# A change to a kernel

A Trainium2 kernel in raw Bass. Each change is traced through the code before it is run; then its result is given, and at the end why.

## The inputs

From the reference program:

~~~python
D_MODEL = 1024
BATCH = 1
SEQ = 256
DEPTH = 2
N_EVEN = (DEPTH + 1) // 2
N_ODD = DEPTH // 2
MLA_HEADS = 8
MLA_Q_RANK = 384
MLA_KV_RANK = 256
MLA_NOPE = 64
MLA_ROPE = 32
MLA_V = 64
MLA_QK = MLA_NOPE + MLA_ROPE
Q_BLOCK = 128
RET_HEADS = 8
RET_DK = 64
RET_DV = 64
RET_CHUNK = 128
RET_DECAY_BASE = 5.0
GLA_HEADS = 4
GLA_DK = 128
GLA_DV = 256
GLA_GATE_RANK = 16
GLA_TAU = 16.0
GLA_CHUNK = 64
D_FF = 2816
CONV_W = 3
ROPE_THETA = 10000.0
EPS = 1e-6
EVEN_SPLIT = (MLA_Q_RANK, MLA_KV_RANK, MLA_ROPE,
              RET_HEADS * RET_DK, RET_HEADS * RET_DK, RET_HEADS * RET_DV, RET_HEADS * RET_DV)
EVEN_IN = MLA_Q_RANK + MLA_KV_RANK + MLA_ROPE + 2 * RET_HEADS * RET_DK + 2 * RET_HEADS * RET_DV
EVEN_OUT = MLA_HEADS * MLA_V + RET_HEADS * RET_DV
ODD_SPLIT = (GLA_HEADS * GLA_DK, GLA_HEADS * GLA_DK, GLA_HEADS * GLA_DV, GLA_HEADS * GLA_DV,
             GLA_GATE_RANK, GLA_GATE_RANK)
ODD_OUT = GLA_HEADS * GLA_DV
GRID_W = 64
CTX_LEN = 256
ATT_HEADS = 8
def setup_inputs(seed=0):
    out = dict(first_inputs(seed))
    for name, value in second_inputs(seed + 1).items():
        if name != "x":
            out[name + "_2"] = value
    return out
def setup_inputs(seed=0):
    import zlib
    import numpy as np
    out = dict(_drawn_inputs(seed))
    spreads = {}
    factors = {'mla_q_norm': 8.0,
     'mla_kv_norm': 8.0,
     'mla_q_head_norm': 8.0,
     'mla_k_head_norm': 8.0,
     'ret_out_norm': 4.107,
     'gla_b_gate_fwd': 3.365,
     'gla_b_gate_bwd': 3.527,
     'gla_out_norm': 3.943,
     'ffn_conv_b': 3.226,
     'norm1_g_2': 7.67,
     'norm2_g_2': 5.42,
     'conv_b_2': 64.0,
     'attn_sink_2': 8.0,
     'g_att_2': 8.0,
     'g_ml_2': 8.0,
     'b_router_2': 6.631,
     'final_g_2': 7.998}
    for name, (base, spread) in spreads.items():
        noise = np.random.default_rng([zlib.crc32(name.encode()), seed]).standard_normal(out[name].shape)
        drawn = base * np.exp(spread * noise) if base else spread * noise
        out[name] = jnp.asarray(drawn.astype(out[name].dtype))
    for name, factor in factors.items():
        out[name] = (out[name] * factor).astype(out[name].dtype)
    return out
~~~

## The kernel

This version passes the check below. Parts that the changes do not touch are left out, as marked.

~~~python
from collections import namedtuple
from contextlib import ExitStack
import numpy as np
import concourse.bass as bass
from concourse import mybir
from concourse.alu_op_type import AluOpType as ALU
ACT = mybir.ActivationFunctionType
AX = mybir.AxisListType
F32 = mybir.dt.float32
I32 = mybir.dt.int32
F32R = mybir.dt.float32r
P = 128
T = 256
TT = T // P
D = 1024
KD = D // P
F = 2816
KF = F // P
EPS = 1e-6
HUGE = 1e30
MH, MQK, MNOPE, MROPE, MV = 8, 96, 64, 32, 64
CQ, CKV = 384, 256
EVEN = dict(cq=0, ckv=384, kr=640, rq=672, rk=1184, rv=1696, rg=2208, end=2720)
ODD = dict(q=0, k=512, v=1024, r=2048, gf=3072, gb=3088, end=3104)
RH, RD = 8, 64
GH, GK, GV, GC, GR, TAU = 4, 128, 256, 64, 16, 16.0
AH, AG, AD = 8, 2, 64
LH, LK, LV = 4, 64, 128
CAP = 15.0
NE = 8
IN2 = dict(q=0, k=512, v=640, conv=768, mv=1280, o=1792, g=2304)
SLOTS = 6
HIS = 3
SLOT = 2048
CPE = KF + KF // 2
# ... lines 36 to 57 left out
Piece = namedtuple("Piece", "name at row0 row1 col0 col1")
NP = KF // 2
NM = 256
def size_of(piece):
    parts = piece if isinstance(piece, list) else [piece]
    return sum((p.row1 - p.row0) * (p.col1 - p.col0) for p in parts) // P
def laid_out(weights, piece):
    parts = piece if isinstance(piece, list) else [piece]
    tiles = [weights[p.name][p.at][p.row0:p.row1, p.col0:p.col1].reshape(-1, P, p.col1 - p.col0) for p in parts]
# ... lines 67 to 122 left out
        self.engine, self.sig, self.order, self.steps, self.told = engine, sig, sig(name), 0, {}
# ... lines 124 to 127 left out
    def tell(self, ins, name):
        ins.then_inc(self.sig(name), 1)
        self.told[name] = self.told.get(name, 0) + 1
        self.engine.wait_ge(self.sig(name), self.told[name])
    def wait(self, name, n):
        self.engine.wait_ge(self.sig(name), n)
def build(nc, A, out):
    ctx = ExitStack()
    with ctx:
# ... lines 137 to 139 left out
        def sig(name):
            if name not in sems:
                sems[name] = ctx.enter_context(nc.semaphore(name))
            return sems[name]
# ... lines 144 to 146 left out
        ring, ring_lo = sb_twice("ring", [P, SLOTS, SLOT])
        ring_hi = sb("ring_hi", [P, HIS, SLOT], F32R)
        res = sb("res", [P, 2, KD, T])
        h, h_lo = sb_twice("h", [P, 2, KD, T])
# ... lines 151 to 160 left out
        ps = ctx.enter_context(nc.psum_tensor("ps", [P, 8, 512], F32))
        def keep(name, n):
            return cst[:, CST[name]:CST[name] + n]
        def col(name, i):
            return cols[:, COLS[name] + i:COLS[name] + i + 1]
# ... lines 166 to 176 left out
        pe_ = area(areaA, 0, TT, EVEN["end"])
        qh = area(areaA, 5440, TT, MH, MQK)
        kv = area(areaA, 6976, TT, MH, 128)
# ... lines 180 to 195 left out
        po = area(areaA, 0, TT, ODD["end"])
# ... lines 197 to 223 left out
        h_hi = area(extra, 0, 2, KD, T)
# ... lines 225 to 237 left out
        sel8, before, slots, slot = (moe_const[:, a:b] for a, b in ((0, NE * P), (NE * P, NE * P + P),
                                                                    (NE * P + P, NE * P + 2 * P),
                                                                    (NE * P + 2 * P, NE * P + 2 * P + 2)))
# ... lines 241 to 254 left out
        chunks = []
        slot_loads = [0] * SLOTS
# ... lines 257 to 262 stand in the diff
            return [(sq, x, d) for sq in range(2 - l) for x in range(LH) for d in range(2)]
        Att = namedtuple("Att", "tag items keys nbuf scale dk")
# ... lines 265 to 274 left out
        def _(pe):
# ... lines 276 to 288 left out
            def chunk(src, n, pattern, **dims):
                i = len(chunks)
                assert n == size_of(src)
                view = ring[:, i % SLOTS, 0:n].rearrange(pattern, **dims)
                slot_loads[i % SLOTS] += 16
                chunks.append([src, ring[:, i % SLOTS, 0:n], None, slot_loads[i % SLOTS]])
# ... lines 295 to 308 stand in the diff
                chunks[-1][2] = (chunk_used, used[0])
# ... lines 310 to 313 left out
            def mm(o, l, r, start=True, stop=True):
                return pe.matmul(o, l, r, start=start, stop=stop, skip_group_check=True)
            def mm3(o, left, right, start, stop):
                mm(o, left(0), right(0), start, False)
                mm(o, left(0), right(1), False, False)
                return mm(o, left(1), right(0), False, stop)
            def sum_squares(tag, halves):
# ... lines 321 to 324 left out
                for k in range(KD):
                    m = mm(ps[:, u.bank, 0:n * T], ones, h[:, 0:n, k, :] if n > 1 else h[:, 0, k, :],
# ... lines 327 to 359 stand in the diff
                for t in tiles:
                    pe.wait_ge(sig("mix_ready"), MIXED[tag] + t + 1)
                    for g in range(2):
                        u = take(tag, "mixT", t, g)
                        for j in range(4):
                            f = 4 * g + j
# ... lines 366 to 372 stand in the diff
                    if halves == 1:
# ... lines 374 to 379 stand in the diff
                        release_with(u)
                    else:
# ... lines 382 to 387 stand in the diff
                        release_with(u)
                us = {}
# ... lines 390 to 474 left out
                filled[0] += n
# ... lines 476 to 483 stand in the diff
                for g, (a, n) in enumerate(((0, 3), (3, 2))):
# ... lines 485 to 552 left out
            transpose_mix("even", mix0, range(TT))
            out_project("even_out", ("w_out_even", 0), 1, 2 * (MIXED["even"] + TT))
# ... lines 555 to 569 stand in the diff
# ... lines 570 to 649 left out
# ... lines 650 to 681 stand in the diff
# ... lines 682 to 687 left out
                for t in both:
                    if t < 2 or l == 0:
                        u = take("aqT", l, t)
                        for j in range(4):
                            src = ro[:, t, j * P:(j + 1) * P] if t < 2 else p2[:, t, j * P:(j + 1) * P]
# ... lines 693 to 727 left out
                pe.wait_ge(sig("proj_act"), PROJ[f"mv{l}"])
                pe.wait_ge(sig("proj_dve"), PROJ[f"mv{l}"])
# ... lines 730 to 747 left out
                for n, (sq, x, d) in enumerate(steps):
# ... lines 749 to 752 left out
                    for t in range(TT):
                        tiles = [i for i, s in enumerate(STILES[sq])
# ... lines 755 to 760 left out
                tiles = both if l == 0 else xs
# ... lines 762 to 770 stand in the diff
# ... lines 771 to 901 left out
        def _(sp):
# ... lines 903 to 907 left out
            for n, (src, view, _, _) in enumerate(chunks):
                if n >= SLOTS:
                    sp.wait_ge(*chunks[n - SLOTS][2])
                end = at + P * size_of(src)
                sp.dma_start(view, A["stream"][at:end].rearrange("(p n) -> p n", p=P)).then_inc(slot_full[n % SLOTS], 16)
                at = end
            def load_expert(pair, n):
                e, c = divmod(n, CPE)
                slot = moe["plan"][n][0]
                sp.dma_start(ring[:, slot, :], A["experts"][pair * 2 + e, c, :, :]).then_inc(slot_full[slot], 16)
            for n in range(SLOTS):
                sp.wait_ge(*chunks[moe["chunk"] + n - SLOTS][2])
# ... lines 920 to 922 left out
            with sp.Fori(0, last) as i:
                for n in range(SLOTS, 2 * CPE + SLOTS):
                    sem, value, per = moe["plan"][n - SLOTS][2]
# ... lines 926 to 928 left out
            for n in range(SLOTS, 2 * CPE):
                sem, value, per = moe["plan"][n - SLOTS][2]
                sp.wait_ge(sem, last * per + value)
# ... lines 932 to 934 left out
# ... lines 935 to 940 stand in the diff
# ... lines 941 to 944 left out
            def split_hidden(n, src, hi, lo):
                pool.wait_ge(sig("ffn_val"), n + 1)
# ... lines 947 to 960 stand in the diff
            pool.dma_start(res[:, 1, :, :], A["ctxT"]).then_inc(sig("ctx_loaded"), 16)
# ... lines 962 to 967 stand in the diff
                for n, (sq, x, d) in enumerate(lsteps(l)):
                    pool.wait_ge(sig("lweights"), 16 * l + n + 1)
                    ns = len(STILES[sq])
# ... lines 971 to 977 stand in the diff
# ... lines 978 to 982 left out
            with pool.Fori(0, n_passes * (NE // 2)) as i:
                for e in range(2):
                    for j in range(NP):
                        n = e * NP + j
                        hi, lo = (v[:, 2 * j:2 * j + 2, :].rearrange("p a b -> p (a b)") for v in hid)
# ... lines 988 to 991 left out
                        pool.tensor_tensor(lo, mturn[:, n % 2, :], hi.bitcast(F32),
                                           ALU.subtract).then_inc(sig("moe_hidden"), 1)
# ... lines 994 to 996 left out
        def look(engine, *key):
            u = uses[key]
            engine.wait_ge(bank_full[u.bank], u.nth + 1)
            return u
        def free(lane, ins, u, name=None):
            ins.then_inc(bank_free[u.bank], 1)
# ... lines 1003 to 1011 stand in the diff
                        ins = copy(dst(t, a - c0, b - c0), ps[:, u.bank, 0:b - a])
                        free(lane, ins, u)
            lane.engine.sem_inc(sig(name), 1)
# ... lines 1015 to 1028 left out
        def _(act):
            L = Lane(act, sig, "act_step")
            def copy(dst, src):
                return act.activation(dst, src, ACT.Copy)
            def rstd(dst, src, n):
                L.step(act.activation(dst, src, ACT.Ln, bias=eps, scale=1.0 / n))
            def norm(tag, n, before):
                act.wait_ge(*before)
                L.tell(act.activation(h[:, 0:n, :, :], res[:, 0:n, :, :], ACT.Square), "squares_ready")
                u = look(act, "norm", tag)
                free(L, act.activation(temp[:, 0:n * T], ps[:, u.bank, 0:n * T], ACT.Ln, bias=eps, scale=1.0 / D), u)
                L.tell(act.activation(temp[:, 0:n * T], temp[:, 0:n * T], ACT.Exp, scale=-0.5), "rstd_ready")
# ... lines 1041 to 1056 left out
            def weights_hi(j):
                n = splits[j]
# ... lines 1059 to 1070 stand in the diff
                u = look(act, "modT", i)
# ... lines 1072 to 1086 left out
            L.wait("angle_ready", 1)
# ... lines 1088 to 1095 stand in the diff
                    L.step(act.activation(spare[:, 0:n], pe_[:, t, a:a + n], ACT.Square,
# ... lines 1097 to 1135 left out
                L.tell(act.activation(decay[:, x % 2, :, :], decay[:, x % 2, :, :], ACT.Exp), "ret_d")
# ... lines 1137 to 1160 stand in the diff
                    u = look(act, "gla_T", t, g)
# ... lines 1162 to 1190 left out
            L.wait("gla_sumsq", 1)
# ... lines 1192 to 1213 stand in the diff
                                           bias=cols[0:4, COLS["b_gates"] + 4 * l + g:COLS["b_gates"] + 4 * l + g + 1],
                                           scale=1.0 / CAP), u)
# ... lines 1216 to 1220 left out
                L.wait("proj_dve", PROJ[f"o{l}"])
# ... lines 1222 to 1245 left out
                L.wait("merge_sumsq", l + 1)
# ... lines 1247 to 1261 stand in the diff
                        if m >= 2:
# ... lines 1263 to 1271 left out
            def gathered(dst, half):
                act.activation(xexp[0][:, dst, 4 * half:4 * half + 4, :].rearrange("p k t -> p (k t)"), ps[:, 2, :],
                               ACT.Copy).then_inc(sig("xexp_hi"), 1)
            def turned(i, n):
                act.wait_ge(sig("moe_turn"), i * (2 * NP) + (n + 1))
                act.wait_ge(sig("moe_hidden"), i * (2 * NP) + (n + 1))
                act.activation(mturn[:, n % 2, :], ps[:, 3, 0:NM], ACT.Copy).then_inc(sig("moe_turned"), 1)
            def expert_hi(i, n):
                s, loaded, _ = moe["plan"][n]
                act.wait_ge(slot_full[s], i * moe["per_slot"][s] + loaded)
                sem, value, per = moe["plan"][n - HIS][2]
                act.wait_ge(sem, i * per + (value if n >= HIS else value - per))
                copy(ring_hi[:, (moe["split"] + n) % HIS, :], ring[:, s, :]).then_inc(sig("weights_hi"), 1)
# ... lines 1285 to 1290 left out
            for half in range(2):
                act.wait_ge(sig("gather_full"), half + 1)
# ... lines 1293 to 1318 left out
        def _(dve):
            L = Lane(dve, sig, "dve_step")
            S, TTN, TS, STT = L.step, dve.tensor_tensor, dve.tensor_scalar, dve.scalar_tensor_tensor
            def copy(dst, src):
                return dve.tensor_copy(dst, src)
# ... lines 1324 to 1326 left out
            def norm(n, gain, shift=None, name="h_ready", split=False):
                norms[0] += 1
                L.wait("rstd_ready", norms[0])
                for i in range(n * KD):
                    hf, k = divmod(i, KD)
                    if shift:
                        if k % 4 == 0:
                            S(TTN(h[:, hf, k:k + 4, :], res[:, hf, k:k + 4, :],
                                  bc(temp[:, hf * T:(hf + 1) * T], 1, [P, 4, T]), ALU.mult))
                        ins = TS(h[:, hf, k, :], h[:, hf, k, :], gain(hf, k), shift(hf, k), ALU.mult, ALU.add)
                    else:
                        ins = STT(out=h[:, hf, k, :], in0=res[:, hf, k, :], scalar=gain(hf, k),
                                  in1=temp[:, hf * T:(hf + 1) * T], op0=ALU.mult, op1=ALU.mult)
                    if split:
                        L.tell(ins, "h_raw")
                    else:
# ... lines 1343 to 1352 stand in the diff
                S(TTN(y1, x1, c, ALU.mult))
# ... lines 1354 to 1399 left out
            def mixT(tag, tiles, gain):
                for t in tiles:
                    for g in range(2):
# ... lines 1403 to 1410 stand in the diff
                                free(L, ins, u, "mixT_ready")
# ... lines 1412 to 1435 left out
            c1 = 6.28125
# ... lines 1437 to 1444 left out
            L.tell(TS(ang, ang, 3.141592, -3.141592, ALU.min, ALU.max), "angle_ready")
# ... lines 1446 to 1453 stand in the diff
                    v = pe_[:, t, a:a + n]
# ... lines 1455 to 1459 left out
            for t in range(TT):
                for g, (a, n) in enumerate(((0, 3), (3, 2))):
                    u = look(dve, "mla_cT", t, g)
                    for j in range(n):
                        gain = col("q_norm", j) if g == 0 else col("kv_norm", j)
# ... lines 1465 to 1530 left out
            for t in range(TT):
                v = mix0[:, t, 512:1024]
# ... lines 1533 to 1549 stand in the diff
# ... lines 1550 to 1554 left out
                for m in range(KF):
# ... lines 1556 to 1560 left out
                    L.tell(STT(out=y[:, 0:T - 1], in0=x[:, 1:T], scalar=w[2], in1=y[:, 0:T - 1],
# ... lines 1562 to 1580 stand in the diff
# ... lines 1581 to 1588 left out
            for i in range(4):
                L.wait("gla_kd", i + 1)
                L.wait("proj_act", PROJ["odd_in"])
# ... lines 1592 to 1632 left out
            for t in range(TT):
                v = po[:, t, 0:1024]
# ... lines 1635 to 1640 stand in the diff
# ... lines 1641 to 1644 left out
            for l in range(2):
                for j, name in ((1, "norm1"), (4, "norm2")):
                    g = cols[:, COLS[name] + 8 * l:COLS[name] + 8 * l + 8]
                    m = mods[:, l, 8 * j:8 * j + 8, :]
                    S(STT(out=m, in0=m, scalar=1.0, in1=bc(g, 2, [P, 8, 2]), op0=ALU.add, op1=ALU.mult))
# ... lines 1650 to 1661 stand in the diff
                    w = [col("conv_w2", 20 * l + 4 * i + c) for i in range(5)]
# ... lines 1663 to 1665 left out
                    for i, o in ((0, -2), (1, -1), (3, 1), (4, 2)):
# ... lines 1667 to 1669 left out
                        if i < 4:
# ... lines 1671 to 1678 stand in the diff
                look(dve, "gates", l, 3)
# ... lines 1680 to 1791 left out
                for t in tiles:
# ... lines 1793 to 1795 left out
# ... lines 1796 to 1804 stand in the diff
                        ins = STT(out=v, in0=ps[:, u.bank, hf * T:(hf + 1) * T], scalar=gated(l, 2, hf, m), in1=v,
# ... lines 1806 to 1808 left out
                        else:
# ... lines 1810 to 1829 stand in the diff
# ... lines 1830 to 1958 left out
    I = {k: _np.asarray(v) for k, v in inputs.items()}
# ... lines 1960 to 1992 left out
~~~

## The check

Each version is built for the chip and then run in the instruction-level simulator with its race detector on. The run must end, and the outputs must be finite and agree with the reference within bounds. A version can fail by a data race, a semaphore race, a deadlock, NaN or inf, wrong values, a read of memory that it has not written, or a refusal by the build. The simulator fills memory that was never written with NaN and refuses most reads of bytes that still belong to an earlier tile.

## Change 1, to the kernel above

~~~diff
--- before.py
+++ after.py
@@ -257,6 +257,7 @@
         splits = []
         used = [0]
         moe, ffn2_down = {}, []
+        first_split = {}
         block = ctx.enter_context(nc.Block())
         STILES = {0: [2, 3, 0, 1], 1: [2, 3]}
         def lsteps(l):
@@ -295,14 +296,13 @@
                 pe.wait_ge(slot_full[i % SLOTS], slot_loads[i % SLOTS])
                 return view
             def split_chunk(src, pattern, **dims):
-                i = len(chunks)
-                assert SLOT == size_of(src)
+                i, n = len(chunks), size_of(src)
                 slot_loads[i % SLOTS] += 16
-                chunks.append([src, ring[:, i % SLOTS, :], None, slot_loads[i % SLOTS]])
+                chunks.append([src, ring[:, i % SLOTS, 0:n], None, slot_loads[i % SLOTS]])
                 splits.append(i)
                 pe.wait_ge(sig("weights_lo"), len(splits))
-                return (ring_hi[:, (len(splits) - 1) % HIS, :].rearrange(pattern, **dims),
-                        ring_lo[:, i % SLOTS, :].rearrange(pattern, **dims))
+                return (ring_hi[:, (len(splits) - 1) % HIS, 0:n].rearrange(pattern, **dims),
+                        ring_lo[:, i % SLOTS, 0:n].rearrange(pattern, **dims))
             def release(ins):
                 ins.then_inc(chunk_used, 1)
                 used[0] += 1
@@ -327,33 +327,45 @@
                            k == 0, k == KD - 1)
                 full(m, u)
             norm_count = [0]
-            def project(tag, w, c0, c1, tiles):
+            hs = (h_hi, h_lo)
+            h_tiles = [0, 0]
+            def h_split(n):
+                h_tiles[:] = [h_tiles[1], h_tiles[1] + n * KD]
+            def wait_h(hf, k):
+                pe.wait_ge(sig("h_lo"), h_tiles[0] + hf * KD + k + 1)
+            def project(tag, w, c0, c1, tiles, first=False):
                 for j, a in enumerate(range(c0, c1, 512)):
                     b = min(a + 512, c1)
                     us = []
                     for half in range(2):
-                        v = chunk(Piece(*w, half * 512, (half + 1) * 512, a, b), 4 * (b - a), "p (k c) -> p k c", k=4)
+                        v = split_chunk(Piece(*w, half * 512, (half + 1) * 512, a, b), "p (k c) -> p k c", k=4)
                         for x, t in enumerate(tiles):
                             if half == 0:
                                 us.append(take(tag, j, t))
                             for k in range(4):
                                 kk = 4 * half + k
-                                m = mm(ps[:, us[x].bank, 0:b - a], h[:, t // 2, kk, (t % 2) * P:(t % 2) * P + P],
-                                       v[:, k, :], kk == 0, kk == KD - 1)
+                                if first and j == 0:
+                                    wait_h(t // 2, kk)
+                                m = mm3(ps[:, us[x].bank, 0:b - a],
+                                        lambda s: hs[s][:, t // 2, kk, (t % 2) * P:(t % 2) * P + P],
+                                        lambda s: v[s][:, k, :], kk == 0, kk == KD - 1)
                             if half == 1:
                                 full(m, us[x])
                         if half == 0:
                             release(m)
                     release_with(us[-1])
             def out_project(tag, w, halves, n):
-                pe.wait_ge(sig("mixT_ready"), n)
+                first_split[tag] = len(splits)
                 for c in range(4):
-                    v = chunk(Piece(*w, 0, D, c * 256, (c + 1) * 256), SLOT, "p (k c) -> p k c", k=8)
+                    v = split_chunk(Piece(*w, 0, D, c * 256, (c + 1) * 256), "p (k c) -> p k c", k=8)
                     for m2 in range(2):
                         u = take(tag, 2 * c + m2)
                         for k in range(KD):
-                            m = mm(ps[:, u.bank, 0:halves * T], v[:, k, m2 * P:(m2 + 1) * P],
-                                   h[:, 0:2, k, :] if halves > 1 else h[:, 0, k, :], k == 0, k == KD - 1)
+                            if c == 0 and m2 == 0 and k in (0, 4):
+                                pe.wait_ge(sig("mixT_ready"), n - (k == 0))
+                            m = mm3(ps[:, u.bank, 0:halves * T], lambda s: v[s][:, k, m2 * P:(m2 + 1) * P],
+                                    lambda s: hs[s][:, 0:2, k, :] if halves > 1 else hs[s][:, 0, k, :],
+                                    k == 0, k == KD - 1)
                         full(m, u)
                     release_with(u)
             def transpose_mix(tag, src, tiles):
@@ -366,7 +378,8 @@
                             m = pe.transpose(ps[:, u.bank, j * P:(j + 1) * P], src[:, t, f * P:(f + 1) * P], ident)
                         full(m, u)
             def ffn(tag, wa, wb, wd, halves, first_bank):
-                hs = (h_hi, h_lo)
+                first_split[tag] = len(splits)
+                h_split(halves)
                 for m0 in range(KF):
                     src = [Piece(*w, 0, D, c0 + m0 * P, c0 + (m0 + 1) * P) for w, c0 in (wa, wb)]
                     v = split_chunk(src, "p (k a c) -> p k a c", k=8, a=2)
@@ -374,6 +387,8 @@
                         u = take(tag, "up", m0, bank=m0 % 4)
                         for a in range(2):
                             for k in range(KD):
+                                if m0 == 0 and a == 0:
+                                    wait_h(0, k)
                                 m = mm3(ps[:, u.bank, a * T:(a + 1) * T], lambda s: v[s][:, k, a, :],
                                         lambda s: hs[s][:, 0, k, :], k == 0, k == KD - 1)
                         full(m, u)
@@ -382,6 +397,8 @@
                         for a in range(2):
                             u = take(tag, "up", m0, a, bank=2 * (m0 % 2) + a)
                             for k in range(KD):
+                                if m0 == 0 and a == 0:
+                                    wait_h(1, k)
                                 m = mm3(ps[:, u.bank, :], lambda s: v[s][:, k, a, :], lambda s: hs[s][:, 0:2, k, :],
                                         k == 0, k == KD - 1)
                             full(m, u)
@@ -476,8 +493,9 @@
             pe.wait_ge(sig("cond_ready"), 1)
             fill(FILL["start"])
             sum_squares("even", [0])
-            pe.wait_ge(sig("h_ready"), 1)
-            project("even_in", ("w_in_even", 0), 0, EVEN["end"], range(TT))
+            first_split["even_in"] = len(splits)
+            h_split(1)
+            project("even_in", ("w_in_even", 0), 0, EVEN["end"], range(TT), True)
             fill(FILL["latents"])
             for t in range(TT):
                 pe.wait_ge(sig("mla_c"), t + 1)
@@ -555,15 +573,14 @@
             def first_ffn(l):
                 fill(FILL[f"ffn{l}"])
                 sum_squares(f"ffn{l}", [0])
-                pe.wait_ge(sig("h_ready"), 2 + 2 * l)
-                pe.wait_ge(sig("h_lo"), KD * (l + 1))
                 up = ("ffn_w_up", l)
                 ffn(f"ffn{l}", (up, 0), (up, F), ("ffn_w_down", l), 1, 4)
             first_ffn(0)
             fill(FILL["odd"])
             sum_squares("odd", [0])
-            pe.wait_ge(sig("h_ready"), 3)
-            project("odd_in", ("w_in_odd", 0), 0, ODD["end"], range(TT))
+            first_split["odd_in"] = len(splits)
+            h_split(1)
+            project("odd_in", ("w_in_odd", 0), 0, ODD["end"], range(TT), True)
             pe.wait_ge(sig("proj_act"), PROJ["odd_in"])
             pe.wait_ge(sig("proj_dve"), PROJ["odd_in"])
             for t in range(TT):
@@ -650,32 +667,34 @@
             turn[1] = 8
             for l in range(2):
                 sum_squares(f"n1_{l}", [0, 1])
-                pe.wait_ge(sig("h_ready"), 5 + 2 * l)
                 w = ("w_in_2", l)
                 xs, both = range(TT), range(4)
-                project(f"q{l}", w, 0, 512, both if l == 0 else xs)
-                project(f"kv{l}", w, 512, 768, both)
+                first_split[f"in{l}"] = len(splits)
+                h_split(2)
+                project(f"q{l}", w, 0, 512, both if l == 0 else xs, True)
+                project(f"kv{l}", w, 512, 768, both, l == 1)
                 for c in range(2):
-                    v = chunk(Piece(*w, 0, D, 768 + c * 256, 768 + (c + 1) * 256), SLOT, "p (k c) -> p k c", k=8)
+                    v = split_chunk(Piece(*w, 0, D, 768 + c * 256, 768 + (c + 1) * 256), "p (k c) -> p k c", k=8)
                     for m2 in range(2):
                         u = take("conv", l, 2 * c + m2)
                         for k in range(KD):
                             if l == 0 or c == 1:
-                                m = mm(ps[:, u.bank, :], v[:, k, m2 * P:(m2 + 1) * P], h[:, :, k, :],
-                                       k == 0, k == KD - 1)
+                                m = mm3(ps[:, u.bank, :], lambda s: v[s][:, k, m2 * P:(m2 + 1) * P],
+                                        lambda s: hs[s][:, :, k, :], k == 0, k == KD - 1)
                             else:
-                                m = mm(ps[:, u.bank, 0:T], v[:, k, m2 * P:(m2 + 1) * P], h[:, 0, k, :],
-                                       k == 0, k == KD - 1)
+                                m = mm3(ps[:, u.bank, 0:T], lambda s: v[s][:, k, m2 * P:(m2 + 1) * P],
+                                        lambda s: hs[s][:, 0, k, :], k == 0, k == KD - 1)
                         full(m, u)
                     release_with(u)
                 project(f"mv{l}", w, 1280, 1792, both)
                 project(f"o{l}", w, 1792, 2304, both if l == 0 else xs)
-                v = chunk(Piece(*w, 0, D, 2304, 2320), 128, "p (k c) -> p k c", k=8)
+                v = split_chunk(Piece(*w, 0, D, 2304, 2320), "p (k c) -> p k c", k=8)
                 u = take("gT", l)
                 for t in both:
                     for k in range(KD):
-                        m = mm(ps[:, u.bank, 16 * t:16 * t + 16], h[:, t // 2, k, (t % 2) * P:(t % 2) * P + P],
-                               v[:, k, :], k == 0, k == KD - 1)
+                        m = mm3(ps[:, u.bank, 16 * t:16 * t + 16],
+                                lambda s: hs[s][:, t // 2, k, (t % 2) * P:(t % 2) * P + P],
+                                lambda s: v[s][:, k, :], k == 0, k == KD - 1)
                 full(m, u)
                 release_with(u)
                 pe.wait_ge(sig("gT"), l + 1)
@@ -762,9 +781,9 @@
                 transpose_mix(f"mix{l}", mix2, tiles)
                 out_project(f"out{l}", ("w_out_2", l), 2 if l == 0 else 1, 2 * (MIXED[f"mix{l}"] + len(tiles)))
                 sum_squares(f"n2_{l}", [0, 1] if l == 0 else [0])
-                pe.wait_ge(sig("h_ready"), 6 + 2 * l)
-                if l == 0:
-                    pe.wait_ge(sig("h_lo"), 4 * KD)
+                if l == 1:
+                    pe.wait_ge(sig("h_ready"), 8)
+                else:
                     ffn("ffn2", (("ffn_w1_2", 0), 0), (("ffn_w3_2", 0), 0), ("ffn_w2_2", 0), 2, 4)
             us = []
             for t in range(TT):
@@ -935,6 +954,15 @@
         def _(pool):
             C = A["consts"]
             pool.dma_start(posi, A["pos"]).then_inc(sig("pos_loaded"), 16)
+            rested = [0]
+            def h_rest(n):
+                for i in range(n * KD):
+                    hf, k = divmod(i, KD)
+                    pool.wait_ge(sig("h_hi"), rested[0] + i + 1)
+                    pool.tensor_tensor(h_lo[:, hf, k, :], h[:, hf, k, :], h_hi[:, hf, k, :].bitcast(F32),
+                                       ALU.subtract).then_inc(sig("h_lo"), 1)
+                rested[0] += n * KD
+            h_rest(1)
             pool.wait_ge(sig("mla_qT"), 4)
             pool.dma_start(areaA[:, 5440:6464], C[:, CST["relp"]:CST["relp"] + 1024]).then_inc(sig("rel_loaded"), 16)
             pool.wait_ge(sig("residual"), 1)
@@ -947,14 +975,10 @@
                 pool.tensor_tensor(hi, src, ones[:, 0:1].broadcast_to([P, hi.shape[-1]]), ALU.mult).then_inc(sig("hidden_hi"), 1)
                 pool.wait_ge(sig("hidden_hi"), n + 1)
                 pool.tensor_tensor(lo, src, hi.bitcast(F32), ALU.subtract).then_inc(sig("hidden_ready"), 1)
-            def h_rest(n, first):
-                for i in range(n * KD):
-                    hf, k = divmod(i, KD)
-                    pool.wait_ge(sig("h_hi"), first + i + 1)
-                    pool.tensor_tensor(h_lo[:, hf, k, :], h[:, hf, k, :], h_hi[:, hf, k, :].bitcast(F32),
-                                       ALU.subtract).then_inc(sig("h_lo"), 1)
             for l in range(2):
-                h_rest(1, KD * l)
+                if l:
+                    h_rest(1)
+                h_rest(1)
                 for m in range(KF):
                     split_hidden(KF * l + m, fval[:, m % 2, :], g1[0][:, m, :], g1[1][:, m, :])
             pool.wait_ge(sig("mod_done"), 1)
@@ -962,6 +986,7 @@
             pool.wait_ge(sig("residual"), 4)
             pool.dma_start(areaB[:, 5120:5632], C[:, CST["wmask"]:CST["wmask"] + 512]).then_inc(sig("wmask"), 16)
             for l in range(2):
+                h_rest(2)
                 pool.wait_ge(sig("att_done"), l + 1)
                 pool.dma_start(areaB[:, 2048:3072], C[:, CST["lmask"]:CST["lmask"] + 1024]).then_inc(sig("lmask"), 16)
                 pool.wait_ge(sig("lmask"), 16 * (l + 1))
@@ -971,7 +996,7 @@
                     own = lp[n % 2][:, ns - 2:ns, :]
                     pool.tensor_tensor(own, own, lmask[:, d, :, :], ALU.mult).then_inc(sig("lp"), 1)
                 if l == 0:
-                    h_rest(2, 2 * KD)
+                    h_rest(2)
                     for m in range(KF):
                         if m >= 4:
                             pool.wait_ge(*chunks[ffn2_down[0] + (m - 4) // 2][2])
@@ -1003,9 +1028,10 @@
             lane.engine.wait_ge(bank_free[u.bank], u.nth + 1)
             if name:
                 lane.engine.sem_inc(sig(name), 1)
-        def evacuate(lane, copy, tag, c0, c1, tiles, mine, dst, name):
+        def evacuate(lane, copy, ahead, first, last, tag, c0, c1, tiles, mine, dst, name):
             for j, a in enumerate(range(c0, c1, 512)):
                 b = min(a + 512, c1)
+                ahead(min(first + 2 * j + 4, last))
                 for t in tiles:
                     if t % 2 == mine:
                         u = look(lane.engine, tag, j, t)
@@ -1059,12 +1085,28 @@
                 act.wait_ge(slot_full[n % SLOTS], chunks[n][3])
                 if j >= HIS:
                     act.wait_ge(*chunks[splits[j - HIS]][2])
-                L.tell(copy(ring_hi[:, j % HIS, :], ring[:, n % SLOTS, :]), "weights_hi")
-            def h_rounded(n, first):
+                size = size_of(chunks[n][0])
+                L.tell(copy(ring_hi[:, j % HIS, 0:size], ring[:, n % SLOTS, 0:size]), "weights_hi")
+            his, rounded = [0], [0]
+            def hi_upto(n):
+                while his[0] < n:
+                    weights_hi(his[0])
+                    his[0] += 1
+            def h_rounded(n):
                 for i in range(n * KD):
                     hf, k = divmod(i, KD)
-                    L.wait("h_raw", first + i + 1)
+                    L.wait("h_raw", rounded[0] + i + 1)
                     L.tell(copy(h_hi[:, hf, k, :], h[:, hf, k, :]), "h_hi")
+                rounded[0] += n * KD
+            def mixT_hi(tag, tiles, gain):
+                for t in tiles:
+                    for g in range(2):
+                        u = look(act, tag, "mixT", t, g)
+                        for j in range(4):
+                            f = 4 * g + j
+                            dst, src = h_hi[:, t // 2, f, (t % 2) * P:(t % 2 + 1) * P], ps[:, u.bank, j * P:(j + 1) * P]
+                            scale = 1.0 if gain(f) is None else gain(f)
+                            L.tell(act.activation(dst, src, ACT.Copy, scale=scale), "mixT_hi")
             filled = [0]
             def turned_mod(i):
                 l, c = divmod(i, MOD_PIECES // 2)
@@ -1088,8 +1130,11 @@
             L.step(act.activation(sin, ang, ACT.Sin))
             L.tell(act.activation(cos, ang, ACT.Sin, scale=0.5), "sin_ready")
             fill(FILL["start"])
+            j = first_split["even_in"]
+            hi_upto(j + 2)
             norm("even", 1, (sig("x_loaded"), 16))
-            evacuate(L, copy, "even_in", 0, EVEN["end"], range(TT), 0, lambda t, a, b: pe_[:, t, a:b], "proj_act")
+            h_rounded(1)
+            evacuate(L, copy, hi_upto, j, j + 12, "even_in", 0, EVEN["end"], range(TT), 0, lambda t, a, b: pe_[:, t, a:b], "proj_act")
             L.wait("proj_dve", PROJ["even_in"])
             for t in range(TT):
                 for i, (a, n) in enumerate(((0, CQ), (CQ, CKV))):
@@ -1137,24 +1182,31 @@
             L.wait("ret_sumsq", 1)
             rstd(stat[:, 0:16], stat[:, 0:16], RD)
             L.tell(act.activation(stat[:, 0:16], stat[:, 0:16], ACT.Exp, scale=-0.5), "ret_rstd")
+            def project_out(tag, mix, tiles, gain):
+                j = first_split[tag]
+                hi_upto(j + 2)
+                mixT_hi(mix, tiles, gain)
+                hi_upto(j + 4)
             fill(FILL["even_mix"])
+            project_out("even_out", "even", range(TT), lambda f: col("ret_g", f - 4) if f >= 4 else None)
             def ffn1(l):
                 fill(FILL[f"ffn{l}"])
-                j = l * CPE
-                weights_hi(j)
-                weights_hi(j + 1)
+                j = first_split[f"ffn{l}"]
+                hi_upto(j + 2)
                 norm(f"ffn{l}", 1, (sig("residual"), 1 + 2 * l))
-                h_rounded(1, KD * l)
+                h_rounded(1)
                 for m in range(CPE):
-                    if m + 2 < CPE:
-                        weights_hi(j + m + 2)
+                    hi_upto(j + min(m + 3, CPE))
                     if m < KF:
                         L.wait("conv1", KF * l + m + 1)
                         L.tell(act.activation(fsil[:, m % 2, 0:T], fconv[:, m % 2, 0:T], ACT.Silu), "silu1")
             ffn1(0)
             fill(FILL["odd"])
+            j = first_split["odd_in"]
+            hi_upto(j + 2)
             norm("odd", 1, (sig("residual"), 2))
-            evacuate(L, copy, "odd_in", 0, ODD["end"], range(TT), 0, lambda t, a, b: po[:, t, a:b], "proj_act")
+            h_rounded(1)
+            evacuate(L, copy, hi_upto, j, j + 14, "odd_in", 0, ODD["end"], range(TT), 0, lambda t, a, b: po[:, t, a:b], "proj_act")
             L.wait("proj_dve", PROJ["odd_in"])
             for t in range(TT):
                 for g in range(2):
@@ -1192,22 +1244,27 @@
             rstd(stat[:, 0:8], stat[:, 0:8], GV)
             L.tell(act.activation(stat[:, 0:8], stat[:, 0:8], ACT.Exp, scale=-0.5), "gla_rstd")
             fill(FILL["odd_mix"])
+            project_out("odd_out", "odd", range(TT), lambda f: col("gla_g", f))
             ffn1(1)
             turned_mod(MOD_PIECES - 1)
             act.sem_inc(sig("mod_done"), 1)
             for l in range(2):
                 if l == 0:
                     L.wait("ctx_loaded", 16)
+                j = first_split[f"in{l}"]
+                hi_upto(j + 2)
                 norm(f"n1_{l}", 2, (sig("residual"), 4 + 2 * l))
+                h_rounded(2)
                 before, after = in_stages(l)
-                for tag, a, b, tiles, dst in before:
-                    evacuate(L, copy, tag, a, b, tiles, 0, dst, "proj_act")
+                for i, (tag, a, b, tiles, dst) in enumerate(before):
+                    evacuate(L, copy, hi_upto, j + 2 * i, j + 11, tag, a, b, tiles, 0, dst, "proj_act")
                 for c in range(4):
+                    hi_upto(j + 7 + c // 2)
                     L.wait("conv2", 4 * l + c + 1)
                     v = conv[:, c, :] if l == 0 or c >= 2 else conv[:, c, 0:T]
                     L.tell(act.activation(v, v, ACT.Silu), "conv_done")
-                for tag, a, b, tiles, dst in after:
-                    evacuate(L, copy, tag, a, b, tiles, 0, dst, "proj_act")
+                for i, (tag, a, b, tiles, dst) in enumerate(after):
+                    evacuate(L, copy, hi_upto, j + 6 + 2 * i, j + 11, tag, a, b, tiles, 0, dst, "proj_act")
                 for g in range(4):
                     u = look(act, "gates", l, g)
                     free(L, act.activation(gates[0:4, g, :], ps[0:4, u.bank, :], ACT.Tanh,
@@ -1247,15 +1304,15 @@
                 rstd(stat[:, 0:16], stat[:, 0:16], LV)
                 rstd(stat[:, 16:20], stat[:, 16:20], 512)
                 L.tell(act.activation(stat[:, 0:20], stat[:, 0:20], ACT.Exp, scale=-0.5), "merge_rstd")
+                project_out(f"out{l}", f"mix{l}", range(4) if l == 0 else range(TT),
+                            lambda f: col("g_att", 4 * l + f) if f < 4 else col("g_ml", 4 * l + f - 4))
                 if l == 0:
-                    weights_hi(2 * CPE)
-                    weights_hi(2 * CPE + 1)
+                    hi_upto(first_split["ffn2"] + 2)
                 norm(f"n2_{l}", 2 - l, (sig("residual"), 5 + 2 * l))
                 if l == 0:
-                    h_rounded(2, 2 * KD)
+                    h_rounded(2)
                     for m in range(CPE):
-                        if m + 2 < CPE:
-                            weights_hi(2 * CPE + m + 2)
+                        hi_upto(first_split["ffn2"] + min(m + 3, CPE))
                         if m >= KF:
                             continue
                         u = look(act, "ffn2", "up", m, 0)
@@ -1343,10 +1400,15 @@
                         S(ins)
                 dve.sem_inc(sig(name), 1)
             def weights_lo(j):
-                s = splits[j] % SLOTS
+                s, n = splits[j] % SLOTS, size_of(chunks[splits[j]][0])
                 L.wait("weights_hi", j + 1)
-                L.tell(TTN(ring_lo[:, s, :], ring[:, s, :], ring_hi[:, j % HIS, :].bitcast(F32), ALU.subtract),
+                L.tell(TTN(ring_lo[:, s, 0:n], ring[:, s, 0:n], ring_hi[:, j % HIS, 0:n].bitcast(F32), ALU.subtract),
                        "weights_lo")
+            los, turned = [0], [0]
+            def lo_upto(n):
+                while los[0] < n:
+                    weights_lo(los[0])
+                    los[0] += 1
             def rope(x1, x2, y1, y2, c, s, t1, t2):
                 S(TTN(t1, x1, s, ALU.mult))
                 S(TTN(t2, x2, s, ALU.mult))
@@ -1403,8 +1465,16 @@
                         u = look(dve, tag, "mixT", t, g)
                         for j in range(4):
                             f = 4 * g + j
-                            dst, src = h[:, t // 2, f, (t % 2) * P:(t % 2 + 1) * P], ps[:, u.bank, j * P:(j + 1) * P]
-                            ins = copy(dst, src) if gain(f) is None else TS(dst, src, gain(f), None, ALU.mult)
+                            at = (slice(None), t // 2, f, slice((t % 2) * P, (t % 2 + 1) * P))
+                            src, hi = ps[:, u.bank, j * P:(j + 1) * P], h_hi[at].bitcast(F32)
+                            if j == 0:
+                                turned[0] += 4
+                                L.wait("mixT_hi", turned[0])
+                            if gain(f) is None:
+                                ins = TTN(h_lo[at], src, hi, ALU.subtract)
+                            else:
+                                ins = STT(out=h_lo[at], in0=src, scalar=gain(f), in1=hi, op0=ALU.mult,
+                                          op1=ALU.subtract)
                             if j < 3:
                                 S(ins)
                             else:
@@ -1446,8 +1516,10 @@
             L.wait("sin_ready", 1)
             S(TTN(cos, cos, cos, ALU.mult))
             S(TS(cos, cos, -2.0, 1.0, ALU.mult, ALU.add))
-            norm(1, lambda hf, k: col("mix_even", k))
-            evacuate(L, copy, "even_in", 0, EVEN["end"], range(TT), 1, lambda t, a, b: pe_[:, t, a:b], "proj_dve")
+            j = first_split["even_in"]
+            lo_upto(j + 2)
+            norm(1, lambda hf, k: col("mix_even", k), split=True)
+            evacuate(L, copy, lo_upto, j, j + 12, "even_in", 0, EVEN["end"], range(TT), 1, lambda t, a, b: pe_[:, t, a:b], "proj_dve")
             L.wait("mla_c_rstd", 1)
             for t in range(TT):
                 for i, (a, n) in enumerate(((0, CQ), (CQ, CKV))):
@@ -1533,17 +1605,18 @@
                 v3 = v.rearrange("p (a b) -> p a b", a=8)
                 S(TTN(v3, v3, bc(stat[:, 8 * t:8 * t + 8], 2, [P, 8, 64]), ALU.mult))
                 L.tell(TTN(v, v, pe_[:, t, EVEN["rg"]:EVEN["end"]], ALU.mult), "mix_ready")
+            lo_upto(first_split["even_out"] + 2)
             mixT("even", range(TT), lambda f: col("ret_g", f - 4) if f >= 4 else None)
             def add_out(tag):
                 for m in range(KD):
+                    lo_upto(first_split[tag] + min(m // 2 + 3, 4))
                     u = look(dve, tag, m)
                     free(L, TTN(res[:, 0, m, :], ps[:, u.bank, 0:T], res[:, 0, m, :], ALU.add), u)
                 dve.sem_inc(sig("residual"), 1)
             add_out("even_out")
             def ffn1(l):
-                j = l * CPE
-                weights_lo(j)
-                weights_lo(j + 1)
+                j = first_split[f"ffn{l}"]
+                lo_upto(j + 2)
                 norm(1, lambda hf, k: col("ffn", 8 * l + k), split=True)
                 def product(m):
                     u = uses[f"ffn{l}", "up", m]
@@ -1562,19 +1635,20 @@
                                op0=ALU.mult, op1=ALU.add), "conv1")
                     if m:
                         product(m - 1)
-                    weights_lo(j + m + 2)
+                    lo_upto(j + m + 3)
                 product(KF - 1)
-                for m in range(KF + 2, CPE):
-                    weights_lo(j + m)
+                lo_upto(j + CPE)
                 for q in range(4):
                     u = look(dve, f"ffn{l}", "down", 0, q)
                     v = res[:, 0, 2 * q:2 * q + 2, :].rearrange("p a b -> p (a b)")
                     free(L, TTN(v, ps[:, u.bank, :], v, ALU.add), u)
                 dve.sem_inc(sig("residual"), 1)
             ffn1(0)
-            norm(1, lambda hf, k: col("mix_odd", k))
+            j = first_split["odd_in"]
+            lo_upto(j + 2)
+            norm(1, lambda hf, k: col("mix_odd", k), split=True)
             S(dve.memset(gA, 0.0))
-            evacuate(L, copy, "odd_in", 0, ODD["end"], range(TT), 1, lambda t, a, b: po[:, t, a:b], "proj_dve")
+            evacuate(L, copy, lo_upto, j, j + 14, "odd_in", 0, ODD["end"], range(TT), 1, lambda t, a, b: po[:, t, a:b], "proj_dve")
             for t in range(TT):
                 u = look(dve, "gla_gT", t)
                 free(L, copy(gaT[0:GR, :, t * P:(t + 1) * P],
@@ -1635,6 +1709,7 @@
                 v3 = v.rearrange("p (a b) -> p a b", a=4)
                 S(TTN(v3, v3, bc(stat[:, 4 * t:4 * t + 4], 2, [P, 4, GV]), ALU.mult))
                 L.tell(TTN(v, v, po[:, t, ODD["r"]:ODD["r"] + 1024], ALU.mult), "mix_ready")
+            lo_upto(first_split["odd_out"] + 2)
             mixT("odd", range(TT), lambda f: col("gla_g", f))
             add_out("odd_out")
             ffn1(1)
@@ -1650,12 +1725,15 @@
             def gated(l, j, hf, m):
                 return mods[:, l, 8 * j + m, hf:hf + 1]
             for l in range(2):
-                norm(2, lambda hf, k: gated(l, 1, hf, k), lambda hf, k: gated(l, 0, hf, k))
+                j = first_split[f"in{l}"]
+                lo_upto(j + 2)
+                norm(2, lambda hf, k: gated(l, 1, hf, k), lambda hf, k: gated(l, 0, hf, k), split=True)
                 L.tell(dve.memset(vaug[:, :, :, LV:LV + 1], 1.0), "vaug_ones")
                 before, after = in_stages(l)
-                for tag, a, b, tiles, dst in before:
-                    evacuate(L, copy, tag, a, b, tiles, 1, dst, "proj_dve")
+                for i, (tag, a, b, tiles, dst) in enumerate(before):
+                    evacuate(L, copy, lo_upto, j + 2 * i, j + 11, tag, a, b, tiles, 1, dst, "proj_dve")
                 for c in range(4):
+                    lo_upto(j + 7 + c // 2)
                     u = look(dve, "conv", l, c)
                     x = ps[:, u.bank, :].rearrange("p (a b) -> p a b", a=2)
                     y = conv[:, c, :].rearrange("p (a b) -> p a b", a=2)
@@ -1671,8 +1749,8 @@
                             S(ins)
                         else:
                             free(L, ins, u, "conv2")
-                for tag, a, b, tiles, dst in after:
-                    evacuate(L, copy, tag, a, b, tiles, 1, dst, "proj_dve")
+                for i, (tag, a, b, tiles, dst) in enumerate(after):
+                    evacuate(L, copy, lo_upto, j + 6 + 2 * i, j + 11, tag, a, b, tiles, 1, dst, "proj_dve")
                 u = look(dve, "gT", l)
                 free(L, copy(gT, ps[:, u.bank, 0:64].rearrange("p (a b) -> p a b", a=4)), u, "gT")
                 L.wait("proj_act", PROJ[f"kv{l}"])
@@ -1796,9 +1874,11 @@
                     S(TTN(v, v, p2[:, t, 768:1280], ALU.mult))
                     v = mix2[:, t, 0:512]
                     L.tell(TS(v, v, stat[:, 16 + t:17 + t], None, ALU.mult), "mix_ready")
+                lo_upto(first_split[f"out{l}"] + 2)
                 mixT(f"mix{l}", tiles, lambda f: col("g_att", 4 * l + f) if f < 4 else col("g_ml", 4 * l + f - 4))
                 nh = 2 - l
                 for m in range(KD):
+                    lo_upto(first_split[f"out{l}"] + min(m // 2 + 3, 4))
                     u = look(dve, f"out{l}", m)
                     for hf in range(nh):
                         v = res[:, hf, m, :]
@@ -1810,20 +1890,18 @@
                             free(L, ins, u)
                 dve.sem_inc(sig("residual"), 1)
                 if l == 0:
-                    weights_lo(2 * CPE)
-                    weights_lo(2 * CPE + 1)
+                    lo_upto(first_split["ffn2"] + 2)
                 norm(nh, lambda hf, k: gated(l, 4, hf, k), lambda hf, k: gated(l, 3, hf, k), split=l == 0)
                 if l == 0:
                     for m in range(CPE):
                         if m >= KF:
-                            if m + 2 < CPE:
-                                weights_lo(2 * CPE + m + 2)
+                            lo_upto(first_split["ffn2"] + min(m + 3, CPE))
                             continue
                         u = look(dve, "ffn2", "up", m, 1)
                         ug = uses["ffn2", "up", m, 0]
                         dve.wait_ge(bank_free[ug.bank], ug.nth + 1)
                         free(L, TTN(g2[:, m, :], ps[:, u.bank, :], fsil[:, m % 2, :], ALU.mult), u, "ffn_val")
-                        weights_lo(2 * CPE + m + 2)
+                        lo_upto(first_split["ffn2"] + m + 3)
                     for hf in range(2):
                         for q in range(4):
                             u = look(dve, "ffn2", "down", hf, q)
~~~

### Trace

1. The diff, hunk by hunk.
- `first_split = {}`: host dict from tag to split index.
- `split_chunk`: any size `n`, views cut to `0:n` in `ring`, `ring_hi`, `ring_lo`.
- `h_split`, `wait_h`, `project`, `out_project`: three-pass products on `h_hi`/`h_lo`, waits on `h_lo`, `mixT_ready`.
- `ffn`: waits on `h_lo` per tile k.
- PE stages even, odd, layer 2: `h_ready` waits removed, conv and gT chunks split.
- Pool: `h_rest` hoisted, run for every split norm.
- `evacuate`: gains `ahead, first, last`.
- ACT: `hi_upto`, running `rounded`, `mixT_hi`, `project_out`.
- DVE: `weights_lo` sized, `lo_upto`, `mixT` writes `h_lo`, split norms, new semaphore `mixT_hi`.

2. Sizes. `size_of` for a project half is 512*(b-a)/128 = 4(b-a): 2048 for 512 columns, 640 for even's last 160, 128 for odd's last 32. gT: 1024*16/128 = 128, viewed with k=8, c=16. ACT copies `0:size`, DVE subtracts `0:n`, PE reads `0:n`. The ranges agree, so no stale tail is read.

3. Split counts. Even: 2720/512 gives 6 stages, 12 splits, against `j + 12`. Odd: 3104/512 gives 7 stages, 14 splits, against `j + 14`. Layer 2: q 2, kv 2, conv 2, mv 2, o 2, gT 1 = 11, against `j + 11`. Out projections: 4, against `j + 4`. All match.

4. Does running ahead deadlock in `project`? Split s waits for split s-3 to be used (`if j >= HIS`). Before evacuating stage 0, ACT asks for j..j+3; j+3 needs split j used. PE uses split j in half 0, needing lo of j, made by `lo_upto(j + 2)` before the norm. Middle stage 3: `ahead(j+10)`, last index j+9 needs j+6, the first half of stage 3, whose lo came with stage 2's `ahead(j+8)`. Last even stage 5: min(j+14, j+12) adds nothing. Each wait points to an earlier PE release, so the chain closes.

5. Layer 2. q: up to j+4; kv: first = j+2, up to j+6, index j+5 needs j+2, kv's first half. Four tiles take four banks, and `turn[1] = 8` leaves four others. Conv c=0: j+7, index j+6 needs j+3. c=2: j+8, index j+7 needs j+4, the first conv chunk, used after outputs 0 and 1. mv: j+10, index j+9 needs j+6, mv's first half. o: j+11, index j+10 needs j+7. PE needs mv's second half j+7, covered at c=2. The body of `in_stages` is left out; this follows PE's order q, kv, conv, mv, o. No cycle shows.

6. Out projection. ACT: `hi_upto(j + 2)`, `mixT_hi`, then `hi_upto(j + 4)`. DVE: two los, `mixT`, then `min(m // 2 + 3, 4)`: m=0 asks for index j+2, m=2 for j+3, which needs split j used. PE's c=0 needs only split j and the mixes; outputs 0 and 1 are already evacuated at m=2. Closed.

7. `h` counts. PE `h_split`: even 8, ffn0 8, odd 8, ffn1 8, in0 16, ffn2 16, in1 16. ACT `h_rounded` runs in the same order. Pool: `h_rest(1)` once; l=0 once; l=1 twice; then 2 for in0, 2 for ffn2, 2 for in1. Sequences equal. In `wait_h(1, k)` the value is base+8+k+1, met by tile (1, k). At l=1 the q stage uses tiles 0, 1 only, and `project(f"kv{l}", ..., l == 1)` adds waits for half 1. The n2_1 norm is unsplit and PE waits `h_ready` 8, the eighth norm: even, ffn0, odd, ffn1, then four in layer 2.

8. Is Pool stuck before something others need? First `h_rest(1)` needs only DVE's norm and ACT's rounding; the relp DMA waits for `mla_qT`, later than that. `wmask` is issued before `h_rest(2)`, and lmask waits for `att_done`. In ffn2 the rest comes after the lp loop, as before. No inversion.

9. mixT pair. ACT reads the bank four times, each `L.tell(..., "mixT_hi")`. DVE does `turned[0] += 4` and waits at j=0, so its reads of that bank follow ACT's: no bank conflict. DVE then frees the bank, so PE's next write follows both. For PE, groups go (t0,g0), (t0,g1), (t1,g0), (t1,g1): n-1 = after the last g=0, so f 0..3 of all tiles are there at k=0; n at k=4 covers the rest. In layer 2 with four tiles the same holds. Value: hi = rounded src*gain, lo = src*gain - hi; gains match on both engines.

10. Legality. ACT reads PSUM and SBUF; an ACTIVATE takes scale as a `[128,1]` pointer per the Trainium skill's ScalarE page, and `ACT.Copy` is used already. DVE's `STT` has one PSUM tensor input and one SBUF input, within the PSUM page's limit of one. Pool touches only SBUF. Matmul operands are the hi/lo views already multiplied in `ffn`.

11. Overwriting `h_hi`/`h_lo`. `mixT_hi` comes after PE transposes whose bank_full follows the earlier matmuls; MATMULs complete in program order (TensorE page). Pool's reads precede `h_lo`, which PE awaited. ACT's next `Square` into `h` waits for `residual`, sent after every out bank is read. If `h` and `h_lo` share bytes, no one reads raw `h` between Pool's subtraction and the next norm: conv, gT, project and out_project now all read `hs`. ACT's rounding precedes Pool's subtraction through `h_hi`. Closed.

12. Expert loop. Last users of `ring_hi` are now out1's splits rather than ffn2's. `expert_hi` for n<3 waits `value - per`. Independently, norm n2_1 on ACT waits for `residual` 7, which DVE sends after the last out1 bank is full, so those matmuls are complete. `moe["split"]` is the running offset for the slots; its assignment is left out.

13. Ffn loops: ACT `min(m + 3, CPE)` gives m+2 as last index, as before. DVE after m=21 stands at j+24 and `lo_upto(j + CPE)` finishes 33. ffn2 likewise.

14. Lifetime of `h_hi = area(extra, 0, 2, KD, T)`: it now lives during projections and mixes. What else lies in `extra` is left out, so no overlap is shown by the printed lines.

15. Weighing. Counts, waits, sizes and engine rules all close. The riskiest new access is ACT's `mixT_hi` write and shared PSUM read, closed by `L.wait("mixT_hi", turned[0])`. The unseen layout of `extra` remains the main doubt. Forecast: it passes.

Verdict before the run: it passes the check (chance of passing: 73 in 100).

### Result

The version passed the check. It also gave the right result on a Trainium2 chip.

## Why change 1 passed

A near version failed with a data race:

~~~text
PsumBankConflict: PSUM bank conflict (core 0): DVE READ(ps) and the earlier Activation READ(ps) both use PSUM bank 1, partitions 0-31, and nothing orders them: the earlier instruction is Activation instruction #158 and engine DVE is only synchronized with Activation instructions through #155.
Prior Instruction I-14772 : ACT Activation wait:S[mixT_hi]>=3 out=[dt.float32r@extra_set+768:[[4096, 128], [1, 128]]] in=[dt.float32@ps_set+896:[[4096, 128], [1, 128]], 0, 1, 0] func=ActivationFunctionType.Copy  update:S[mixT_hi]++1
[cut]
~~~

From that version to this one:

~~~diff
--- before.py
+++ after.py
@@ -1468,6 +1468,7 @@
                             at = (slice(None), t // 2, f, slice((t % 2) * P, (t % 2 + 1) * P))
                             src, hi = ps[:, u.bank, j * P:(j + 1) * P], h_hi[at].bitcast(F32)
-                            turned[0] += 1
-                            L.wait("mixT_hi", turned[0])
+                            if j == 0:
+                                turned[0] += 4
+                                L.wait("mixT_hi", turned[0])
                             if gain(f) is None:
                                 ins = TTN(h_lo[at], src, hi, ALU.subtract)
~~~

`mixT` now has two readers of one PSUM bank. ACT makes four `h_hi` tiles from it in `mixT_hi`, and DVE reads the same bank to form `h_lo`. The deciding rule is bank-wide: the PSUM page counts two engines' reads of one bank and quadrant as a collision, even at different columns, and the message reports READ against READ.

The lines that keep it right are `if j == 0:`, `turned[0] += 4` and `L.wait("mixT_hi", turned[0])`. DVE's first read of a bank waits for all four ACT reads. DVE's `free` on its fourth read holds off the next PE write to that bank, and ACT's `look` waits for the bank of its next group to be filled, so ACT cannot read this bank again before DVE is done with it.

The near version added 1 and waited for each j. That orders each `h_hi` tile before its use, but leaves ACT reading the later columns while DVE starts. The message fits. ACT #158 reads `ps_set+896`, which is bank 1, column 384, so j = 3. It writes `extra_set+768`, which is f = 3, and carries `wait:S[mixT_hi]>=3`. DVE is synchronized only through #155, likely the j = 0 read, so the DVE instruction is likely its own j = 0 read. The passing version also ran correctly on the chip; the near version was not run there.

The trace in hindsight. The forecast was right. Step 9 decided it: four ACT reads per bank, `turned[0] += 4`, and a wait at j=0 before DVE's first read. The near version shows that this wait prevents the bank conflict. Step 5 assumed the body of `in_stages`, step 12 the assignment of `moe["split"]`, and step 14 left open what else lies in `extra`; the pass settles these doubts for this version. Step 11 left open whether `h` and `h_lo` share bytes, and argued safety either way.

To carry over. When a change makes a second engine read a PSUM bank that another engine reads in several instructions, check that the first read on the second engine waits for the last one on the first, not only for the tile it consumes.
